# A change to a kernel

A Trainium2 kernel in Tile. Each change is traced through the code before it is run; then its result is given, and at the end why.

## The inputs

From the reference program:

~~~python
D_MODEL = 1024
BATCH = 1
SEQ = 512
DEPTH = 2
DEC_BATCH = 8
DEC_SEQ = 8
PAST_LEN = 2048
PAGE_SIZE = 128
N_EVEN = (DEPTH + 1) // 2
N_ODD = DEPTH // 2
RMS_EPS = 1e-6
D_FF = 4 * D_MODEL
D_A = D_MODEL // 2
DH_A = 64
H_A = D_A // DH_A
BRANCHES = ((128, 1), (512, 4), (2048, 16))
WINDOW = max(w for w, _ in BRANCHES)
ATTN_QBLK = 128
D_B = D_MODEL - D_A
CH_B = 16
G_B = D_B // CH_B
P_B = 64
D_INNER = 2 * D_MODEL
P_C = 64
H_C = D_INNER // P_C
G_C = 4
J_C = H_C // G_C
N_C = 128
CONV_K = 4
CONV_DIM = D_INNER + 2 * G_C * N_C
SSD_CHUNK = 128
kernel_name = 'hybrid_dilated_s5_ssd_decoder_step'
~~~

The reference program's inputs, by name, type and shape:

~~~text
x_prompt: float32 [1, 512, 1024]
x_sample: float32 [8, 8, 1024]
cache_k: float32 [1, 8, 2048, 8, 64]
cache_v: float32 [1, 8, 2048, 8, 64]
state_s5: float32 [1, 8, 32, 64, 2]
state_conv: float32 [1, 8, 3, 3072]
state_ssm: float32 [1, 8, 32, 64, 128]
norm_mix_pre: float32 [2, 1024]
norm_mix_post: float32 [2, 1024]
norm_mlp_pre: float32 [2, 1024]
norm_mlp_post: float32 [2, 1024]
w_mlp_up: float32 [2, 1024, 4096]
w_mlp_down: float32 [2, 4096, 1024]
w_in_even: float32 [1, 1024, 2048]
w_out_even: float32 [1, 1024, 1024]
s5_lambda_re: float32 [1, 32, 64]
s5_lambda_im: float32 [1, 32, 64]
s5_log_dt: float32 [1, 32]
s5_b_re: float32 [1, 32, 64, 16]
s5_b_im: float32 [1, 32, 64, 16]
s5_c_re: float32 [1, 32, 16, 64]
s5_c_im: float32 [1, 32, 16, 64]
s5_d: float32 [1, 32, 16]
s5_w_glu: float32 [1, 512, 512]
s5_b_glu: float32 [1, 512]
w_in_odd: float32 [1, 1024, 5152]
conv_w: float32 [1, 4, 3072]
conv_b: float32 [1, 3072]
dt_bias: float32 [1, 32]
a_log: float32 [1, 32]
d_skip: float32 [1, 32]
gnorm_w: float32 [1, 2048]
w_out_odd: float32 [1, 2048, 1024]
~~~

## The kernel

This version passes the check below. Parts that the changes do not touch are left out, as marked.

~~~python
import math
from contextlib import ExitStack
import numpy as np
import concourse.bass as bass
import concourse.tile as tile
from concourse import mybir
F32 = mybir.dt.float32
F32R = mybir.dt.float32r
ACTF = mybir.ActivationFunctionType
ALU = mybir.AluOpType
AX = mybir.AxisListType
PSUM = bass.MemoryType.PSUM
DRAM = bass.MemoryType.DRAM
D_MODEL, SEQ, DB, DS, PAST = 1024, 512, 8, 8, 2048
TS = DB * DS
T = SEQ + TS
HALF = T // 2
HV = ((0, HALF), (HALF, T))
D_FF = 4096
H_A, DH = 8, 64
G_B, P_B, CH = 32, 64, 16
NCH5 = DB + SEQ // 8
D_INNER, H_C, P_C, G_C, N_C = 2048, 32, 64, 4, 128
CONV_DIM = D_INNER + 2 * G_C * N_C
EPS = 1e-6
NEG = -1e30
SLOPES = np.power(2.0, -8.0 * np.arange(1, H_A + 1) / H_A).astype(np.float32)
KEYS = np.array([p for p in range(PAST - 512) if p % 16 < DS] + list(range(PAST - 512, PAST)))
NKT = len(KEYS) // 128
NKB = len(KEYS) // 256
MAGIC = 1.5 * 2.0 ** 23
TWO_PI_HI = 6.28125
TWO_PI_LO = 2.0 * math.pi - 6.28125
PI_LO = 3.1415925
def _log_count(d):
    d = np.asarray(d)
    c = ((d >= 0) & (d <= 128)).astype(np.int64)
    c += (d >= 0) & (d <= 512) & (d % 4 == 0)
    c += (d >= 0) & (d <= 2048) & (d % 16 == 0)
    return np.where(c > 0, np.log(np.maximum(c, 1)), NEG)
def _constants():
# ... lines 42 to 58 left out
    i16 = np.tile(np.eye(16), (8, 1))
# ... lines 60 to 76 left out
def _blocks(w):
    k, m = w.shape
    return w.reshape(k // 1024, 8, 128, m // 128, 128).transpose(3, 0, 2, 1, 4)
def host_inputs(x):
# ... lines 81 to 95 left out
    o["w_out_o"] = f("w_out_odd")[0].reshape(G_C, 4, 128, 4, 2, 128).transpose(0, 3, 2, 4, 1, 5)
    ck, cv = f("cache_k")[0][:, KEYS], f("cache_v")[0][:, KEYS]
    o["ck"] = ck.reshape(DB, NKB, 256, 4, 128).transpose(0, 1, 4, 3, 2)
    o["cv"] = cv.reshape(DB, NKB, 2, 128, 512).transpose(0, 1, 3, 2, 4)
    nw = np.stack([f(n) for n in ("norm_mix_pre", "norm_mix_post", "norm_mlp_pre", "norm_mlp_post")])
    o["normw"] = nw.reshape(8, 8, 128).transpose(2, 0, 1).reshape(128, 64)
# ... lines 102 to 111 left out
    col = lambda n: np.pad(np.tile(f(n)[0], 3), (0, 32))[:, None]
# ... lines 113 to 119 left out
OUTS = {
# ... lines 121 to 128 left out
def unpack(r):
# ... lines 130 to 134 left out
    s5 = r["s5"].reshape(2, P_B, 2, 16, 9).transpose(4, 3, 0, 1, 2).reshape(9, G_B, P_B, 2)
    cv = r["conv"].reshape(128, 24, 9, 3).transpose(2, 3, 1, 0).reshape(9, 3, CONV_DIM)
    sp = r["ssm_p"].transpose(0, 2, 1).reshape(1, 1, H_C, P_C, N_C)
    ss = r["ssm_s"].transpose(1, 0, 3, 2).reshape(1, DB, H_C, P_C, N_C)
    return (
        c(y[:SEQ].reshape(1, SEQ, D_MODEL)), c(y[SEQ:].reshape(DB, DS, D_MODEL)),
        c(k[:SEQ].reshape((1, 1, SEQ) + hd)), c(v[:SEQ].reshape((1, 1, SEQ) + hd)),
        c(s5[:1][None]), c(cv[:1][None]), c(sp),
        c(k[SEQ:].reshape((1, DB, DS) + hd)), c(v[SEQ:].reshape((1, DB, DS) + hd)),
        c(s5[1:][None]), c(cv[1:][None]), c(ss),
    )
def merge(streams, order, tc, up):
    for name in order:
        if up.get(name):
            with tc.high_priority(up[name]):
                next(streams[name], None)
        else:
            next(streams[name], None)
    for g in streams.values():
        for _ in g:
            pass
class _Squares:
    def __init__(self, k, n, ways="p", off=()):
        self.k, self.n, self.i, self.ways = k, n, 0, ways
        self.acc, self.off = {}, dict(off)
# ... lines 160 to 175 left out
    def rstd(self, n_feat, out=None):
        k = self.k
        ps = k.axps("rstd1")[:, :HALF]
        sums = list(self.acc.values())
        for i, s in enumerate(sums):
            k.last = k.nc.tensor.matmul(ps, k.ones, s, start=(i == 0), stop=(i == len(sums) - 1))
        r = out if out is not None else k.scratch("nr", 2)
        k.act(r, ps, ACTF.Ln, bias=k.eps, scale=1.0 / n_feat)
        k.act(r, r, ACTF.Exp, scale=-0.5)
        return r
class _Kernel:
    def __init__(self, tc, a, ctx):
        self.tc, self.nc, self.a, self.ctx = tc, tc.nc, a, ctx
        self.per = ctx.enter_context(tc.tile_pool(name="per", bufs=1))
        self.drp = ctx.enter_context(tc.tile_pool(name="drp", bufs=1, space=DRAM))
        self.hring = self.per, "h", 4
        self.late = None
        self.n = self.blocks = self.turn = 0
        self.share = SHARE_EVEN
        self.groups, self.pins, self.last = 0, [], None
        self.mx, self.spare = None, []
    def nm(self, s):
        self.n += 1
        return f"{s}_{self.n}"
    def banks(self, es, **bufs):
        self.ps_bufs = bufs
        self.psp = es.enter_context(self.tc.tile_pool(name=self.nm("ps"), bufs=1, space=PSUM, reuse_waits="tile"))
    def bank(self, kind, name):
        return self.psp.tile([128, 512], F32, tag=kind, name=self.nm(name), bufs=self.ps_bufs[kind])
    def mmps(self, name):
        return self.bank("mm", name)
    def axps(self, name):
        return self.bank("ax", name)
    def accps(self, name):
        return self.bank("acc", name)
    def dacps(self, name):
        return self.bank("dac", name)
    def trps(self, name):
        return self.bank("tr", name)
    def pick(self, ways, i):
        return {"m": self.mmps, "x": self.axps, "t": self.trps, "a": self.accps}[ways[i % len(ways)]]
    def block(self, src, shape, ring=None, cuts=1, queue=None):
        pool, tag, bufs = ring or (self.per, "w", NW)
        t = pool.tile([128, 1024], F32, tag=tag, name=self.nm("w"), bufs=bufs)
        if len(shape) == 2:
            v = t.rearrange("p (a b) -> p a b", a=shape[0])
        else:
            v = t.rearrange("p (a b c) -> p a b c", a=shape[0], b=shape[1])
        n = shape[0] // cuts
        for i in range(cuts):
            (queue or self.nc.sync).dma_start(v[:, i * n:i * n + n], src[:, i * n:i * n + n])
        return v
    def half_tile(self, ring, dt=F32):
        pool, tag, bufs = ring
        return pool.tile([128, 8, HALF], dt, tag=tag, name=self.nm(tag), bufs=bufs)
    def halves(self, ring):
        return [self.half_tile(ring) for _ in HV]
    def parts(self, ring=None):
        return self.half_tile(ring or self.hring, F32R), self.half_tile(ring or self.hring, F32R)
    def act(self, out, in_, func, **kw):
        return self.nc.scalar.activation(out, in_, func, **kw)
    def copy_a(self, out, in_, **kw):
        return self.nc.scalar.activation(out, in_, ACTF.Identity, **kw)
    def part_tiles(self):
        if self.spare:
            k = self.spare.pop(0)
            return [self.mx.tile([128, 4 * HALF], F32R, tag=f"at{k}{p}", name=self.nm("w" + p), bufs=1)[:, :1024]
                    .rearrange("p (a b) -> p a b", a=8) for p in "hl"]
        pool, bufs = self.wp
        return [pool.tile([128, 8, 128], F32R, tag="w" + p, name=self.nm("w" + p), bufs=bufs) for p in "hl"]
    def split_block(self, src, ring=None, cuts=1):
        raw = self.block(src, (8, 128), ring, cuts)
        hi, lo = self.part_tiles()
        self.blocks += 1
        by_dma = self.share and self.blocks % self.share == 0
        n = 8 // cuts
        for i in range(cuts):
            f = lambda t: t[:, i * n:i * n + n].rearrange("p a b -> p (a b)")
            self.copy_a(f(hi), f(raw))
            if by_dma:
                self.copy_a(f(lo), f(raw), scale=-1.0)
                self.nc.gpsimd.dma_start(f(lo), f(raw), accum_op=ALU.add)
            else:
                self.nc.vector.tensor_tensor(f(lo), f(raw), f(hi).bitcast(F32), ALU.subtract)
        return hi, lo
    def pin(self, place):
        if place:
            self.pins.append((self.groups + place[0], place[1], self.last.ins))
    def product(self, c, *args, **kw):
        with ExitStack() as es:
            for g, ch, ins in self.pins:
                if (g, ch) == (self.groups, c) or c == 0 and 0 < self.groups - g < 4:
                    es.enter_context(self.tc.issue_after(ins))
            self.nc.tensor.matmul(*args, **kw)
    def project3(self, *args):
        for _ in self.project3_steps(*args):
            pass
# ... lines 273 to 290 left out
    def split_into(self, hi, lo, t):
        self.copy_a(hi, t)
        self.nc.vector.tensor_tensor(lo, t, hi.bitcast(F32), ALU.subtract)
    def ln_exp_table(self):
        self.tc.keep_in_program_order(self.nc.scalar.preload_act_table_set("natural_log_exp_and_others"))
    def scratch(self, tag, bufs):
        if self.late is None:
            self.turn += 1
            pool, t, n = ((self.ea, "ap", NAP), (self.eb, "ds", NDS), (self.eb, "dpt", NDP))[self.turn % 3 if tag[0] == "n" else 0]
            return pool.tile([128, HALF], F32, tag=t, name=self.nm(tag), bufs=n)
        return self.late.tile([128, HALF], F32, tag=tag, name=self.nm(tag), bufs=bufs)
    def rstd(self, srcs, n_feat, out=None, ways="p", off=()):
        sums = _Squares(self, len(srcs), ways, off)
        for s in srcs:
            sums.add(s)
        return sums.rstd(n_feat, out)
    def nw(self, kind, layer, c):
        i = (kind * 2 + layer) * 8 + c
        return self.normw[:, i:i + 1]
    def scaled(self, out, in_, wcol, r):
        return self.nc.vector.scalar_tensor_tensor(out, in_, wcol, r, op0=ALU.mult, op1=ALU.mult)
# ... lines 312 to 325 left out
    def weighted(self, x, h, pre, c):
        wc = self.nw(*pre, c)
        self.copy_a(h[0][:, c, :], x[:, c, :], scale=wc)
        self.nc.vector.scalar_tensor_tensor(h[1][:, c, :], x[:, c, :], wc, h[0][:, c, :].bitcast(F32),
                                            op0=ALU.mult, op1=ALU.subtract)
    def normed(self, x, h, pre, r):
        for c in range(8):
            t = self.scratch("nht", 2)
            self.scaled(t, x[:, c, :], self.nw(*pre, c), r)
            self.split_into(h[0][:, c, :], h[1][:, c, :], t)
    def start(self):
        nc, per, a = self.nc, self.per, self.a
        self.ident = per.tile([128, 128], F32, name="ident")
        self.normw = per.tile([128, 64], F32, name="normw")
        self.ones = per.tile([128, 128], F32, name="ones")
        self.eps = per.tile([128, 1], F32, name="eps")
        nc.scalar.preload_act_table_set("natural_log_exp_and_others")
        nc.vector.memset(self.ones, 1.0)
        nc.vector.memset(self.eps, EPS)
    def even(self):
        nc, tc, a, per = self.nc, self.tc, self.a, self.per
        nB = 1280 + 256
        nE = nB + 17 + 64 + 16
        with ExitStack() as es:
            ep, ea, eb, ev = (es.enter_context(tc.tile_pool(name=n, bufs=1)) for n in ("ep", "ea", "eb", "ev"))
# ... lines 351 to 357 left out
            qk_tile = lambda n: ea.tile([128, 8, T], F32, tag="qk", name=n, bufs=1)
# ... lines 359 to 368 left out
            self.pe_ = ev.tile([128, 824], F32, name="pe_")
            nc.sync.dma_start(self.pe_, a["pe"][:, :824])
            self.ce = eb.tile([128, nE], F32, name="ce")
# ... lines 372 to 374 left out
            r0 = ev.tile([128, T], F32, name="r0")
# ... lines 376 to 382 left out
            vt = ep.tile([128, 4, 512], F32, name="vt")
            vs = eb.tile([64, 512], F32, name="vs")
            ud = self.drp.tile([8, 512, NCH5], F32, name="ud")
            tmp = {}
            def evac(m, hf, ps):
# ... lines 388 to 396 left out
                elif m < 12:
                    if hf == 0:
                        tmp[m] = ev.tile([128, T], F32, tag="vf", name=self.nm("vf"), bufs=NVF)
# ... lines 400 to 402 left out
                else:
                    if hf == 0:
                        tmp[m] = ev.tile([128, 8, NCH5], F32, tag="vf", name=self.nm("us"), bufs=NVF)
# ... lines 406 to 414 left out
            def v_tokens(i, vf):
                nc.scalar.dma_start(a["vT"][i], vf)
                ps = self.pick(PS_V, 0)("v_tokens")
                for t in range(4):
                    nc.tensor.transpose(ps[:, t * 128:t * 128 + 128], vf[:, t * 128:t * 128 + 128], self.ident)
                self.copy_a(vt[:, :, i * 128:i * 128 + 128], ps.rearrange("p (a b) -> p a b", a=4))
                ps = self.pick(PS_V, 1)("v_tokens")
                nc.tensor.transpose(ps[:64, :128], vf[:, SEQ:], self.ident)
                nc.vector.tensor_copy(vs[:, i * 128:i * 128 + 128], ps[:64, :128])
            one = lambda ms: [[(m, 0), (m, 1)] for m in ms]
            proj = lambda rounds: self.project3_steps(lambda m: w[m, 0], rounds, self.chunk(h), evac, ready, lambda m: (eb, "kv", NKV) if m in EARLY else None)
            rounds = [[(12, 0), (13, 0), (12, 1), (13, 1)]] + one(P_ORDER)
            ug = []
            def s5():
                u, gl = self.s5_load(ud)
                ug.append(gl)
                yield from self.s5(u, gl)
            pnew = eb.tile([TS, 4, 4, 32], F32, name="pnew")
            qbd = eb.tile([128, 4, 4, 2, 32], F32, name="qbd")
            nc.gpsimd.memset(qbd, 0.0)
            nc.sync.dma_start(self.ce[:, :nB], a["ce"][:, :nB])
            def sample():
                for b2 in range(2):
                    for e in range(2):
                        rows = slice(e * 64, e * 64 + 64)
                        col = 16 * b2 + 8 * e
                        for c in range(4):
                            nc.gpsimd.tensor_copy(qbd[rows, c, :, b2, col:col + 8],
                                                  qk[rows, c, SEQ:].rearrange("p (i b t) -> p b i t", b=2, t=8)[:, b2])
                for i in range(4):
                    yield from self.attn_sample(i, qk, qbd, pnew)
            def prompt():
                for c in range(4):
                    yield from self.attn_prompt(c, qk, vt)
            o = []
            def glu():
                o.extend(self.parts() for _ in HV)
                yield from self.s5_glu(ug[0], o)
            merge({"p": proj(rounds), "s": s5(), "d": sample(), "a": prompt(), "g": glu()}, MERGE, tc, UP)
            for hf in range(2):
                if hf:
# ... lines 456 to 459 left out
    def attn_prompt(self, c, qk, vt):
# ... lines 461 to 463 left out
        for e in range(2):
            strips.append(self.ep.tile([128, 512], F32, tag="strip", name=self.nm("strip"), bufs=2))
            nc.sync.dma_start(strips[e], a["strips"][2 * c + e])
        for qb in range(4):
            nk = (qb + 1) * 128
            pts = []
            for e in range(2):
# ... lines 471 to 473 left out
                p = self.ea.tile([128, 512], F32, tag="ap", name=self.nm("ap"), bufs=NAP)
                st = self.ep.tile([128, 3], F32, tag="ast", name=self.nm("ast"), bufs=4)
# ... lines 476 to 483 left out
                pt = self.ep.tile([128, 512], F32, tag="apt", name=self.nm("apt"), bufs=NPT)
# ... lines 485 to 496 left out
    def attn_sample(self, pair, qk, qbd, pnew):
# ... lines 498 to 500 left out
        st = self.eb.tile([128, 10], F32, tag="dst", name=self.nm("dst"), bufs=2)
        ss, widths = [], []
        nb = [0]
        def ring():
            nb[0] += 1
            ways = RINGS[pair]
            return {"k": (self.eb, "kv", NKV), "w": None, "h": (ev, "wh", NSE), "l": (ev, "wl", NSE)}[ways[nb[0] % len(ways)]]
        for i in range(nbank):
# ... lines 509 to 524 left out
            s = self.eb.tile([128, 512], F32, tag="ds", name=self.nm("ds"), bufs=NDS)
# ... lines 526 to 538 left out
        for i in range(nbank):
# ... lines 540 to 545 left out
            pt = self.eb.tile([128, 512], F32, tag="dpt", name=self.nm("dpt"), bufs=NDP)
# ... lines 547 to 557 left out
        for j in range(NKB):
            for b2 in range(2):
                vb = self.block(a["cv"][2 * pair + b2, j], (2, 512), ring())
                for i in range(2):
                    kt = 2 * j + i
# ... lines 563 to 568 left out
        on = self.eb.tile([128, 256], F32, tag="ds", name=self.nm("don"), bufs=NDS)
# ... lines 570 to 579 left out
    def attn_sample_new(self, qk, vs, pnew):
        ps = self.trps("attn_sample5")
        for c in range(4):
            self.nc.tensor.matmul(ps[:, c * 128:c * 128 + 128], vs[:, c * 128:c * 128 + 128],
                                  pnew[:, c].rearrange("p a b -> p (a b)"), start=True, stop=True)
        p5 = ps.rearrange("p (c b e t) -> p c b e t", c=4, b=8, e=2)
        for e in range(2):
            rows = slice(e * 64, e * 64 + 64)
            for c in range(4):
                out = qk[rows, c, SEQ:].rearrange("p (b t) -> p b t", t=8)
                self.nc.vector.tensor_tensor(out, out, p5[rows, c, :, e, :], ALU.add)
    def reduce_angle(self, t, k):
        v = self.nc.vector
        v.tensor_scalar(k, t, 1.0 / (2.0 * math.pi), MAGIC, ALU.mult, ALU.add)
        v.tensor_scalar(k, k, MAGIC, None, ALU.subtract)
        v.scalar_tensor_tensor(t, k, -TWO_PI_HI, t, op0=ALU.mult, op1=ALU.add)
        v.scalar_tensor_tensor(t, k, -TWO_PI_LO, t, op0=ALU.mult, op1=ALU.add)
        v.tensor_scalar(t, t, PI_LO, -PI_LO, ALU.min, ALU.max)
    def s5_small(self):
# ... lines 599 to 605 left out
        sm = lambda n, s: ev.tile([128] + s, F32, name=n)
# ... lines 607 to 613 left out
        ang = ev.tile([128, 2, 16, 17], F32, tag="q4", name="ang", bufs=NQ4)
        angk = ev.tile([128, 2, 16, 17], F32, tag="q4", name="angk", bufs=NQ4)
        kb = kvec.unsqueeze(1).to_broadcast([128, 16, 17])
        mag = ev.tile([128, 16, 17], F32, tag="q4", name="mag", bufs=NQ4)
# ... lines 618 to 646 left out
        b_in = ev.tile([128, 2, 16, 16], F32, tag="q4", name="b_in", bufs=NQ4)
        nc.sync.dma_start(b_in.rearrange("p r g c -> p (r g c)"), self.a["pe"][:, 824:])
        bb = sm("bb", [2, 16, 16])
        t2 = ev.tile([128, 16, 16], F32, tag="q4", name="t2", bufs=NQ4)
# ... lines 651 to 667 left out
    def s5_mats(self, qd):
# ... lines 669 to 672 left out
        cl = ev.tile([128, 2, 4, 9, 16], F32, tag="cl", name=self.nm("cl"), bufs=1)
# ... lines 674 to 676 left out
        t1 = t2 = ev.tile([128, 4, 9, 16], F32, tag="q4", name=self.nm("tmp"), bufs=NQ4)
# ... lines 678 to 684 left out
        bp = ev.tile([128, 2, 4, 8, 16], F32, tag="q4", name=self.nm("bp"), bufs=NQ4)
        tmp = ev.tile([128, 2, 512], F32, tag="q4", name=self.nm("tmp"), bufs=NQ4)
# ... lines 687 to 697 left out
        bct = ev.tile([128, 2, 512], F32, tag="bct", name=self.nm("bct"), bufs=1)
# ... lines 699 to 713 left out
        hs = ev.tile([128, 128], F32, tag="hs", name=self.nm("hs"), bufs=1)
        self.copy_a(hs, ps[:, :128])
        nc.vector.scalar_tensor_tensor(hs[:, 0:16], self.i16, self.s5d[:, qd:qd + 1], hs[:, 0:16], op0=ALU.mult, op1=ALU.add)
        hd = self.drp.tile([128, 128], F32, tag="hd", name=self.nm("hd"), bufs=2)
# ... lines 718 to 723 left out
        rot = ev.tile([128, 2, 4, 64], F32, tag="rot", name=self.nm("rot"), bufs=1)
        rk = ev.tile([128, 512], F32, tag="q4", name=self.nm("rk"), bufs=NQ4)
# ... lines 726 to 731 left out
        r8 = ev.tile([128, 4, 64], F32, tag="r8", name=self.nm("r8"), bufs=1)
# ... lines 733 to 735 left out
    def s5_load(self, ud):
        u = self.ev.tile([128, 32, NCH5], F32, name="u")
        gl = self.ea.tile([128, 4, 8, NCH5], F32, name="gl")
        for tau in range(8):
            self.nc.scalar.dma_start(u[tau * 16:tau * 16 + 16], ud[tau].rearrange("(g c) j -> c g j", c=16))
        return u, gl
    def s5(self, u, gl_):
        nc, ev, a = self.nc, self.ev, self.a
        tt, pt = nc.vector.tensor_tensor, nc.gpsimd.tensor_tensor
        for qd in range(4):
# ... lines 746 to 749 left out
            x = ev.tile([128, 2, 4, NCH5], F32, tag="s5x", name=self.nm("s5x"), bufs=1)
# ... lines 751 to 758 left out
            w = ev.tile([128, 4, 4, 64], F32, tag="q4", name=self.nm("w"), bufs=NQ4)
# ... lines 760 to 771 left out
            ss = ev.tile([128, 2, 4, NCH5 + 1], F32, tag="s5s", name=self.nm("s5s"), bufs=1)
# ... lines 773 to 785 left out
            q = ev.tile([128, 4, 4, 8], F32, tag="s5q", name=self.nm("s5q"), bufs=1)
# ... lines 787 to 795 left out
            ysb = ev.tile([NCH5, 8, 128], F32, tag="q4", name=self.nm("ysb"), bufs=NQ4)
# ... lines 797 to 838 left out
    def chunk(h):
        return lambda c, hf: (h[hf][0][:, c, :], h[hf][1][:, c, :])
    def out_proj_even(self, o, done):
        m = self.halves(self.mring)
        sums = [_Squares(self, 8, SQ_M[hf]) for hf in range(2)]
        w = self.a["w_out_e"]
        def evac(i, hf, ps):
            self.copy_a(m[hf][:, i, :], ps)
            sums[hf].add(m[hf][:, i, :])
            if i == 7:
                done(hf, m[hf], sums[hf])
        self.project3(lambda i: w[i, 0], self.rounds(range(8), last=TAIL), self.chunk(o), evac)
    def rounds(self, ms, first=0, last=0):
        ms = list(ms)
        n = len(ms) - last
        by_half = lambda t: [[(i, hf) for hf in range(2) for i in t]] if t else []
        return by_half(ms[:first]) + [[(i, 0), (i, 1)] for i in ms[first:n]] + by_half(ms[n:])
    def mlp(self, layer, h, r, mx, done):
# ... lines 857 to 860 left out
        e1 = [mx.tile([128, HALF], F32, tag=f"e1{i}", name=self.nm("e1"), bufs=1) for i in range(4)]
        for seg in range(4):
            last = seg == 3
            act = {k: [mx.tile([128, 4 * HALF], F32R, tag=f"a{k}{p}", name=self.nm(f"a{k}"), bufs=1)
# ... lines 865 to 868 left out
            def up(i, hf, ps):
                kh, j = divmod(i % 8, 4)
                t = m[0][:, i, :] if seg == 0 and hf == 0 else mx.tile([128, HALF], F32, tag="a2t", name=self.nm("a2t"), bufs=NC)
# ... lines 872 to 877 left out
                if not last and hf == 1:
                    sub = lambda o, a, b: nc.gpsimd.tensor_tensor(o, a, b, ALU.subtract)
                    if kh == 0:
                        t1 = keep["t1", j] = mx.tile([128, HALF], F32, tag="a2t", name=self.nm("a2t"), bufs=NC)
# ... lines 882 to 903 left out
            def down(i, hf, ps):
                out = m[hf][:, i, :]
                nc.vector.tensor_tensor(out, out, ps, ALU.add)
                sums[hf].add(out)
                if i == 7:
                    done(hf, m[hf], sums[hf])
            self.project3(lambda i: dn_w[i, seg], self.rounds(range(8), last=TAIL),
                          lambda c, hf: [p[:, c % 4, :] for p in act[names[c // 4, hf]]], down)
    def pair_parts(self, src, i, mx):
        nc = self.nc
        raw = self.block(src(2 * i), (8, 128)), self.block(src(2 * i + 1), (8, 128), (mx, "w2", 2))
        flat = lambda t, a: t[:, 4 * a:4 * a + 4, :].rearrange("p a b -> p (a b)")
        a11, a12, a21, a22 = [flat(w, a) for w in raw for a in range(2)]
        sums = [mx.tile([128, 8, 128], F32, tag="ws", name=self.nm("ws"), bufs=2) for _ in range(2)]
        s1, s2, s4, s3 = [flat(w, a) for w in sums for a in range(2)]
        out = {}
        def split(key, pieces):
            hi, lo = self.part_tiles()
            for a, (k, t) in enumerate(zip(key, pieces)):
                self.copy_a(flat(hi, a), t)
                nc.vector.tensor_tensor(flat(lo, a), t, flat(hi, a).bitcast(F32), ALU.subtract)
                out[k] = lambda c, hi=hi, lo=lo, a=a: (hi[:, 4 * a + c, :], lo[:, 4 * a + c, :])
# ... lines 926 to 944 left out
            kind = bank_of[p]
            if p in begin:
                banks[i, kind] = (self.dacps if i % 2 else self.accps)("pair") if kind == "b" else self.mmps("pair")
            ps = banks[i, kind][:, :HALF]
            for c in range(4):
                wh, wl = parts[i][p](c)
                xh, xl = [t[:, c, :] for t in act[right[p]]]
                go_on = dict(start=False, skip_group_check=p not in begin)
                nc.tensor.matmul(ps, wh, xh, **(dict(start=True) if p in begin and c == 0 else go_on), stop=False)
                nc.tensor.matmul(ps, wh, xl, **go_on, stop=False)
                nc.tensor.matmul(ps, wl, xh, **go_on, stop=c == 3)
            m11, m21, m12, m22 = [m[hf][:, 2 * i + k, :] for hf in range(2) for k in range(2)]
            name, out = {1: (0, e1[i]), 2: (11, m11), 6: (12, m12), 7: (22, m22), 4: (21, m21), 5: (22, m22), 3: (12, m12)}[p]
            if first and (i, name) not in seen:
                seen.add((i, name))
                self.copy_a(out, ps)
            else:
                nc.vector.tensor_tensor(out, out, ps, ALU.add)
    def odd(self, h, spill, done):
        nc, tc, a = self.nc, self.tc, self.a
        tt, v = nc.vector.tensor_tensor, nc.vector
        stt = nc.vector.scalar_tensor_tensor
        with ExitStack() as es:
            ol = es.enter_context(tc.tile_pool(name="ol", bufs=1, reuse_waits="tile"))
            od = es.enter_context(tc.tile_pool(name="od", bufs=1, reuse_waits="tile"))
            self.od = od
            self.wp = es.enter_context(tc.tile_pool(name="ow", bufs=1, side="right", reuse_waits="tile")), NSO
            self.share = SHARE_ODD
            po = ol.tile([128, 96 + 24 + 576 + 2 + 32], F32, name="po")
            co = od.tile([128, 128 + 64 + 4 + 32], F32, name="co")
            d0 = ol.tile([96, T], F32, tag="xs", name="d0", bufs=NXS)
            nc.sync.dma_start(po, a["po"])
            nc.sync.dma_start(co, a["co"][:, :228])
            nc.sync.dma_start(d0, a["co"][:96, 228:])
            self.mask_p, self.mask_s, self.blk = co[:, 0:128], co[:64, 128:192], co[:96, 192:196]
            self.pick4 = co[:, 196:228]
            cw = od.tile([128, 120], F32, name="cw")
            v.tensor_scalar(cw, po[:, 0:120], 0.5, None, ALU.mult)
            cst = po[:, 120:696].rearrange("p (m b k) -> p m b k", m=24, b=8)
            self.dsk, self.gnw = po[:, 698:714], po[:, 714:730]
            cvo = od.tile([128, 24, 27], F32, name="cvo")
            dtr = ol.tile([96, T], F32, tag="xs", name="dtr", bufs=NXS)
            xs, bc, raws, zs = {}, {}, {}, {}
            def conv_tile(m, raw, out):
                acc = od.tile([128, 600], F32, tag="cv", name=self.nm("cacc"), bufs=NCV)
                self.copy_a(acc, raw[:, 0:600], scale=cw[:, 4 * m:4 * m + 1], bias=cw[:, 96 + m:97 + m])
                for k in range(1, 4):
                    stt(acc, raw[:, k:k + 600], cw[:, 4 * m + k:4 * m + k + 1], acc, op0=ALU.mult, op1=ALU.add)
                th = od.tile([128, 600], F32, tag="cv", name=self.nm("cth"), bufs=NCV)
                self.act(th, acc, ACTF.Tanh)
                stt(out[:, 0:SEQ], th[:, 0:SEQ], 1.0, acc[:, 0:SEQ], op0=ALU.add, op1=ALU.mult)
                s_in = lambda t: t[:, 512:600].rearrange("p (b k) -> p b k", b=8)[:, :, 3:11]
                stt(out[:, SEQ:].rearrange("p (b t) -> p b t", b=8), s_in(th), 1.0, s_in(acc), op0=ALU.add, op1=ALU.mult)
            def raw_evac(m, hf, ps):
                lo, hi = HV[hf]
                if hf == 0:
                    raw = raws[m] = od.tile([128, 603], F32, tag="cv", name=self.nm("raw"), bufs=NCV)
                    nc.gpsimd.memset(raw[:, 0:3], 0.0)
                    nc.gpsimd.tensor_copy(raw[:, 515:603].rearrange("p (b k) -> p b k", b=8)[:, :, 0:3], cst[:, m])
                raw = raws[m]
                n = min(hi, SEQ) - lo
                self.copy_a(raw[:, 3 + lo:3 + lo + n], ps[:, :n])
                if hf:
                    smp = raw[:, 515:603].rearrange("p (b k) -> p b k", b=8)
                    self.copy_a(smp[:, :, 3:11], ps[:, n:].rearrange("p (b t) -> p b t", b=8))
                    nc.gpsimd.tensor_copy(cvo[:, m, 0:3], raw[:, 512:515])
                    nc.gpsimd.tensor_copy(cvo[:, m, 3:27].rearrange("p (b k) -> p b k", b=8), smp[:, :, 8:11])
                    return True
                return False
            def evac(mt, hf, ps):
                sl = slice(*HV[hf])
                if mt == 40:
                    v.tensor_scalar(dtr[:, sl], ps[:96], po[:96, 696:697], None, ALU.add)
                    return
                if mt < 16:
                    if mt not in zs:
                        zs[mt] = ol.tile([128, T], F32, tag="z", name=self.nm("z"), bufs=4)
                    th = od.tile([128, HALF], F32, tag="cv", name=self.nm("zth"), bufs=NCV)
                    self.act(th, ps, ACTF.Tanh, scale=0.5)
                    stt(zs[mt][:, sl], th, 1.0, ps, op0=ALU.add, op1=ALU.mult)
                    return
                m = mt - 16
                if not raw_evac(m, hf, ps):
                    return
                raw = raws.pop(m)
                if m < 16:
                    xs[m] = ol.tile([128, T], F32, tag="xs", name=self.nm("xs"), bufs=NXS)
                    conv_tile(m, raw, xs[m])
                else:
                    key = ("B" if m < 20 else "C", (m - 16) % 4)
                    bc[key] = od.tile([128, T], F32, tag=key[0], name=self.nm(key[0]), bufs=2)
                    conv_tile(m, raw, bc[key])
            w = a["w_in_o"]
            hc = self.chunk(h)
            src = lambda m: a["w_dt"][0, 0] if m == 40 else w[m, 0]
            def proj(mts):
                self.project3(src, self.rounds(mts), hc, evac)
            def dt_post():
                big = lambda n: ol.tile([96, T], F32, tag="z", name=self.nm(n), bufs=4)
                self.ln_exp_table()
                e, u = big("e"), big("u")
                stt(e, dtr, -1.0, dtr, op0=ALU.mult, op1=ALU.max)
                self.act(e, e, ACTF.Exp, scale=-1.0)
                v.tensor_scalar(u, e, 1.0, None, ALU.add)
                stt(e, u, -1.0, e, op0=ALU.add, op1=ALU.subtract)
                ln = big("ln")
                self.act(ln, u, ACTF.Ln)
                self.act(u, ln, ACTF.Exp, scale=-1.0)
                tt(e, e, u, ALU.mult)
                tt(ln, ln, e, ALU.subtract)
                stt(dtr, dtr, 0.0, ln, op0=ALU.max, op1=ALU.add)
                av = od.tile([96, 1], F32, name="av")
                self.act(av, po[:96, 697:698], ACTF.Exp)
# ... lines 1058 to 1062 left out
                stk = self.stk = od.tile([128, T], F32R, name="stk")
# ... lines 1064 to 1066 left out
                sel = self.sel = od.tile([128, 32], F32R, name="sel")
# ... lines 1068 to 1077 left out
                tt(tq[r], tq[r], dtr[r], ALU.mult)
                v.tensor_scalar(tq[64:96], acs[64:96], -1.0, None, ALU.mult)
                tok = self.tok = od.tile([128, 5, 96], F32, name="tok")
                ps = self.axps("dt_post1")
                for t in range(5):
                    n = 128 if t < 4 else 64
                    nc.tensor.transpose(ps[:n, t * 96:t * 96 + 96], tq[:, t * 128:t * 128 + n], self.ident[:96, :96])
                v.tensor_copy(tok[:, 0:4, :].rearrange("p a b -> p (a b)"), ps[:, :384])
                v.tensor_copy(tok[:64, 4, :], ps[:64, 384:480])
                tok3 = self.tok3 = od.tile([128, 2, 96], F32, name="tok3")
                ps = self.axps("dt_post3")
                t3 = self.times(tq, 96, 4)
                for q in range(2):
                    nc.tensor.transpose(ps[:, q * 96:q * 96 + 96], t3[:96, q], self.ident[:96, :96])
                v.tensor_copy(tok3.rearrange("p a b -> p (a b)"), ps[:, :192])
                grow = self.grow = od.tile([128, 2, 32], F32, name="grow")
                self.act(grow, tok3[:, :, 64:96], ACTF.Exp, scale=-1.0)
                tot = ol.tile([32, 32, 12], F32, tag="z", name="tot", bufs=4)
                idb = self.ident[:32, :32].unsqueeze(2)
                pa = acs[0:32, 0:SEQ].rearrange("p (c l) -> p c l", c=4)[:, :, 127]
                sa = acs[0:32, SEQ:].rearrange("p (b t) -> p b t", b=8)[:, :, 7]
                tt(tot[:, :, 0:4], pa.unsqueeze(1).to_broadcast([32, 32, 4]), idb.to_broadcast([32, 32, 4]), ALU.mult)
                tt(tot[:, :, 4:12], sa.unsqueeze(1).to_broadcast([32, 32, 8]), idb.to_broadcast([32, 32, 8]), ALU.mult)
                ps = self.axps("dt_post2")
                nc.tensor.matmul(ps[:, :384], self.ones[:32, :], tot.rearrange("p a b -> p (a b)"), start=True, stop=True)
                et = self.et = od.tile([128, 32, 12], F32, name="et")
                self.act(et.rearrange("p a b -> p (a b)"), ps[:, :384], ACTF.Exp)
            m = self.halves(self.mring)
            sums = [_Squares(self, 8, SQ_M[hf]) for hf in range(2)]
            def out_proj(g, gn, rounds):
                for mps, halves in rounds:
                    parts = {}
                    for hf in halves:
                        gh, gl = (gn[hf][:, 4 * i:4 * i + 4] for i in range(2))
                        for mp in mps:
                            if mp not in parts:
                                parts[mp] = self.split_block(a["w_out_o"][g, mp].rearrange("p m k n -> p (m k) n"))
                            wh, wl = parts[mp]
                            for m2 in range(2):
                                ps = self.mmps("out_proj")
                                out = ps[:, :HALF]
                                for k in range(4):
                                    c = 4 * m2 + k
                                    nc.tensor.matmul(out, wh[:, c, :], gh[:, k, :], start=(k == 0), stop=False)
                                    nc.tensor.matmul(out, wh[:, c, :], gl[:, k, :], start=False, stop=False)
                                    nc.tensor.matmul(out, wl[:, c, :], gh[:, k, :], start=False, stop=(k == 3))
                                dst = m[hf][:, 2 * mp + m2, :]
                                if g == 0:
                                    self.copy_a(dst, out)
                                else:
                                    tt(dst, dst, out, ALU.add)
                                if g == G_C - 1:
                                    sums[hf].add(dst)
                                    if 2 * mp + m2 == 7:
                                        done(hf, m[hf], sums[hf])
            x_tiles = lambda g: [16 + 4 * g + i for i in range(4)]
            lead = [40, 32, 36, 16, 17]
            ready = {m: self.split_block(src(m)) for m in lead[:NSO]}
            ow = self.wp
            with tc.tile_pool(name="ld", bufs=1, reuse_waits="tile") as ld:
                self.wp, self.share = (ld, len(lead) - NSO), SHARE_LEAD
                self.project3(src, self.rounds(lead, first=len(lead)), hc, evac, ready)
            self.oa = es.enter_context(tc.tile_pool(name="oa", bufs=1, reuse_waits="tile"))
            self.wp, self.share = ow, SHARE_ODD
            proj([18, 19])
            dt_post()
            both = [((mp,), (0, 1)) for mp in range(4)]
            by_half = [((mp,), (hf,)) for hf in range(2) for mp in range(4)]
            ssd = (None for g in range(G_C) for _ in self.ssd_group(
                g, bc.pop(("B", g)), bc.pop(("C", g)), [xs[4 * g + i] for i in range(4)]))
            gn, nth = {}, dict.fromkeys("sbxzago", 0)
            for part in ODD_ORDER:
                g = nth[part]
                nth[part] += 1
                if part == "s":
                    next(ssd, None)
                elif part == "b":
                    proj([33 + g, 37 + g])
                elif part == "x":
                    proj(x_tiles(g + 1))
                elif part == "z":
                    proj([4 * g + i for i in range(4)])
                elif part == "a":
                    self.gate([xs[4 * g + i] for i in range(4)], [zs.pop(4 * g + i) for i in range(4)])
                elif part == "g":
                    if g + 1 == G_C:
                        self.x = self.halves(self.hring)
                        for hf in range(2):
                            for c in range(8):
                                nc.sync.dma_start(self.x[hf][:, c, :], spill[c][:, slice(*HV[hf])])
                    gn[g] = self.gated_norm(g, [xs.pop(4 * g + i) for i in range(4)])
                elif part == "o":
                    out_proj(g, gn.pop(g), both if g + 1 < G_C else by_half)
            nc.scalar.dma_start(a["conv"], cvo)
    def times(self, t, n, k=3):
        t3 = self.oa.tile([128, 2, 128], F32, tag="t3", name=self.nm("t3"), bufs=NT3)
        self.nc.gpsimd.tensor_copy(
            t3[:n, :, :32 * k].rearrange("p q (k l) -> p q k l", k=k),
            t[:n, SEQ:].rearrange("p (q l) -> p q l", q=2).unsqueeze(2).to_broadcast([n, 2, k, 32]))
        return t3[:, :, :32 * k]
    def three(self, out, src, lo):
        self.copy_a(out, src)
        self.nc.vector.tensor_tensor(out[lo], src[lo], out[lo].bitcast(F32), ALU.subtract)
    def ssd_group(self, g, bt, ct, xg):
        nc, a, od = self.nc, self.a, self.od
        tok, et, stk, sel = self.tok, self.et, self.stk, self.sel
        tt, pt, v = nc.vector.tensor_tensor, nc.gpsimd.tensor_tensor, nc.vector
        stt = nc.vector.scalar_tensor_tensor
        hs = slice(8 * g, 8 * g + 8)
        cb = od.tile([128, 4, 128], F32, tag="cb", name=self.nm("cb"), bufs=1)
        cbs = od.tile([64, 64], F32, tag="cbs", name=self.nm("cbs"), bufs=1)
        ps = self.axps("ssd_group1")
        for c in range(4):
            sl = slice(c * 128, c * 128 + 128)
            nc.tensor.matmul(ps[:, sl], bt[:, sl], ct[:, sl], start=True, stop=True)
        tt(cb, ps.rearrange("p (c l) -> p c l", c=4), self.mask_p.unsqueeze(1).to_broadcast([128, 4, 128]), ALU.mult)
        ps = self.axps("ssd_group2")
        nc.tensor.matmul(ps[:64, :64], bt[:, SEQ:], ct[:, SEQ:], start=True, stop=True)
        tt(cbs, ps[:64, :64], self.mask_s, ALU.mult)
        ps = self.axps("ssd_group3")
        for c in range(4):
            nc.tensor.transpose(ps[:, c * 128:c * 128 + 128], bt[:, c * 128:c * 128 + 128], self.ident)
        btk = od.tile([128, 4, 128], F32, tag="btk", name=self.nm("btk"), bufs=1)
        self.copy_a(btk.rearrange("p a b -> p (a b)"), ps)
        b3 = od.tile([96, 2, 128], F32R, tag="b3", name=self.nm("b3"), bufs=1)
        bms = self.oa.tile([96, 2, 4, 128], F32R, tag="bms", name=self.nm("bms"), bufs=1)
# ... lines 1204 to 1211 left out
        xws = self.oa.tile([96, 2, 512], F32R, tag="xws", name=self.nm("xws"), bufs=1)
        x3 = [self.times(xg[i], 128) for i in range(4)]
        for q in range(2):
# ... lines 1215 to 1217 left out
            t = self.oa.tile([128, 512], F32, tag="t2", name=self.nm("xw3"), bufs=NT2)
# ... lines 1219 to 1222 left out
        xd = self.oa.tile([128, 5, 512], F32, tag="xd", name=self.nm("xd"), bufs=1)
        st = self.oa.tile([128, 3, 512], F32, tag="st", name=self.nm("st"), bufs=1)
        fin = self.oa.tile([128, 512], F32, tag="t2", name=self.nm("fin"), bufs=NT2)
        for c in range(5):
# ... lines 1227 to 1235 left out
            xw = self.oa.tile([128, 512], F32, tag="t2", name=self.nm("xw"), bufs=NT2)
# ... lines 1237 to 1252 left out
        ms = self.oa.tile([64, 8, 64], F32, tag="t2", name=self.nm("ms"), bufs=NT2)
# ... lines 1254 to 1264 left out
        for q in range(2):
            hbs = []
            off = self.axps("ssd_group12")
            for c in range(4):
                hb = self.oa.tile([128, 512], F32, tag="hb", name=self.nm("hb"), bufs=NHB)
# ... lines 1270 to 1273 left out
            yo = self.oa.tile([128, 512], F32, tag="t2", name=self.nm("yo"), bufs=NT2)
            tt(yo.rearrange("p (h d) -> p h d", h=8), off.rearrange("p (h d) -> p h d", h=8),
               self.grow[:, q, 8 * g:8 * g + 8].unsqueeze(2).to_broadcast([128, 8, 64]), ALU.mult)
            for c in range(4):
# ... lines 1278 to 1280 left out
                hn = self.oa.tile([128, 512], F32, tag="t2", name=self.nm("hn"), bufs=NT2)
# ... lines 1282 to 1288 left out
        for i in range(4):
# ... lines 1290 to 1292 left out
            for e in range(2):
# ... lines 1294 to 1296 left out
                mt = self.oa.tile([128, 4, 128], F32, tag="t2", name=self.nm("mt"), bufs=NT2)
# ... lines 1298 to 1302 left out
                ce = self.oa.tile([128, 512], F32, tag="t2", name=self.nm("ce_"), bufs=NT2)
# ... lines 1304 to 1320 left out
    def gate(self, xg, zg):
        for hf in range(2):
            sl = slice(*HV[hf])
            for x, z in zip(xg, zg):
                self.nc.vector.scalar_tensor_tensor(x[:, sl], x[:, sl], 0.5, z[:, sl], op0=ALU.mult, op1=ALU.mult)
    def gated_norm(self, g, xg):
        gn = []
        self.ln_exp_table()
        for hf in range(2):
            sl = slice(*HV[hf])
            r = self.rstd([x[:, sl] for x in xg], D_INNER // G_C, ways=SQ_G)
            gn.append(self.half_tile(self.xring, F32R))
            for i in range(4):
                t = xg[i][:, sl]
                self.scaled(t, t, self.gnw[:, 4 * g + i:4 * g + i + 1], r)
                self.split_into(gn[hf][:, i, :], gn[hf][:, 4 + i, :], t)
        return gn
    def run(self):
# ... lines 1339 to 1342 left out
        late = self.late = self.ctx.enter_context(tc.tile_pool(name="late", bufs=1, reuse_waits="tile"))
# ... lines 1344 to 1348 left out
        xd = self.drp.tile([8, 128, T], F32, name="xd")
        h, r = [], []
        def to_mlp(layer, ring=(None, None)):
            h.clear()
            r.clear()
            def done(hf, m, sums):
                h.append(self.parts(ring[hf]))
                x = self.x[hf]
                self.add_normed(m, sums, hf, (1, layer), lambda c: self.weighted(x, h[hf], (2, layer), c))
                r.append(self.rstd([x[:, c, :] for c in range(8)], D_MODEL, out=self.scratch("nht", 2), ways=SQ_X[hf]))
                self.pin(PINS[1][hf])
            return done
        def to_odd(hf, m, sums):
            x = self.x[hf]
            pre = _Squares(self, 8, SQ_P[hf])
            self.add_normed(m, sums, hf, (3, 0), lambda c: pre.add(x[:, c, :]))
            h2.append(self.parts())
            r2 = pre.rstd(D_MODEL)
            self.pin(PINS[2][hf])
            self.normed(x, h2[hf], (0, 1), r2)
            for c in range(8):
                nc.scalar.dma_start(xd[c][:, slice(*HV[hf])], self.x[hf][:, c, :])
        def to_end(hf, m, sums):
            def out(c):
                (nc.scalar if c % 2 else nc.sync).dma_start(a["yT"][c][:, slice(*HV[hf])], self.x[hf][:, c, :])
            self.add_normed(m, sums, hf, (3, 1), out)
        def mlp_pools(es):
            mx = es.enter_context(tc.tile_pool(name=self.nm("mx"), bufs=1, reuse_waits="tile"))
            self.mx = mx
            self.wp = es.enter_context(tc.tile_pool(name=self.nm("mw"), bufs=1, reuse_waits="tile")), NS
            return mx
# ... lines 1380 to 1389 left out
EVEN_BANKS = dict(mm=3, ax=2, tr=1, acc=1, dac=1)
LATE_BANKS = dict(mm=3, ax=2, tr=1, acc=1, dac=1)
NW = 2
D_FIRST = 66.0
P_ORDER = (14, 15, 0, 1, 2, 3, 4, 5, 6, 7, 8, 9, 10, 11)
N_WARM = 11
UP = {}
CUTS = (2, 2)
SQ_V = ((), ())
PINS = ((None, None), (None, None), (None, None))
PIN = 0
NACC = 2
NSQ = 2
POOL_ADD = (1, 4, 7)
SQ_0 = ("pv", "pv")
SQ_M = ("p", "pv")
SQ_X = ("p", "p")
SQ_P = ("pv", "pv")
SQ_G = "pv"
NS = 5
NSE = 2
NSO = 2
NHB = 4
SHARE_ODD = 3
SHARE_LEAD = 0
SHARE_EVEN = 0
POOL_CB = (3, 7)
NXS = 8
ODD_ORDER = "sssssssbxzagsssssssbxzaogsssssssbxzasogsssssszaogo"
NQ4 = 3
NAP = 3
NDS = 3
NDP = 3
NTM = 1
RINGS = ("k", "k", "k", "k")
NKV = 5
NVF = 2
EARLY = (14, 15, 0, 1, 2, 3, 4, 5, 6, 7)
NPT = 3
PS_DS = ("x", "x", "x", "x")
PS_S = "m"
PS_T = "t"
PS_V = "x"
PS_D = "t"
GLU_Q = 1
PS_Y = "at"
NC = 8
PAIR_STEPS = [(0, 1), (0, 5), (0, 2), (0, 6), (0, 3), (0, 7)]
# ... lines 1438 to 1440 left out
TAIL = 8
NCV = 6
NT2 = 5
NT3 = 5
LEAD = 8
def _schedule():
    t = [("p", 2.95 * i) for i in range(24)]
    for c in range(4):
        t += [("p", V_T0 + V_DT * c), ("p", V_T0 + V_DT * c + 0.1)]
        t += [("a", A_T0 + A_DT * (c + i / 4) + 0.2) for i in range(4)]
    t += [("s", S_T0 + S_DT * i) for i in range(29)]
    t += [("d", D_FIRST + 0.1 * i if i < 2 else D_T0 + D_DT * i) for i in range(37)]
    t += [("g", G_T0 + G_DT * i) for i in range(8)]
    return "".join(n for n, _ in sorted(t, key=lambda z: z[1]))
# ... lines 1455 to 1459 left out
MERGE = _schedule()
def build(tc, aps):
    with ExitStack() as ctx:
        _Kernel(tc, aps, ctx).run()
def kernel(**inputs):
    import concourse.bacc as bacc
    from concourse.bass_utils import run_bass_kernel_spmd
    arrays = host_inputs(inputs)
    nc = bacc.Bacc("TRN2", target_bir_lowering=False, num_devices=1, dynamic_dma_scratch_size=1024)
    aps = {n: nc.dram_tensor(f"in_{n}", v.shape, F32, kind="ExternalInput").ap() for n, v in arrays.items()}
    for n, s in OUTS.items():
        aps[n] = nc.dram_tensor(f"out_{n}", s, F32, kind="ExternalOutput").ap()
    with tile.TileContext(nc, schedule_with_timeline_sim=True) as tc:
        build(tc, aps)
    r = run_bass_kernel_spmd(nc, [{f"in_{n}": v for n, v in arrays.items()}], core_ids=[0])
    return unpack({n: r.results[0][f"out_{n}"] for n in OUTS})
~~~

## The check

Each version is built for the chip and then run in the instruction-level simulator with its race detector on. The run must end, and the outputs must be finite and agree with the reference within bounds. A version can fail by a data race, a semaphore race, a deadlock, NaN or inf, wrong values, a read of memory that it has not written, or a refusal by the build. The simulator fills memory that was never written with NaN and refuses most reads of bytes that still belong to an earlier tile. Tile gives a tile its slot at its first write; tiles of one tag take their slots in the order in which the code first writes them, while other ready work may be reordered; a deadlock over slots is found when the kernel is built.

## Change 1, to the kernel above

~~~diff
--- before.py
+++ after.py
@@ -998,7 +998,8 @@
             def raw_evac(m, hf, ps):
                 lo, hi = HV[hf]
                 if hf == 0:
-                    raw = raws[m] = od.tile([128, 603], F32, tag="cv", name=self.nm("raw"), bufs=NCV)
+                    raw = raws[m] = (ld.tile([128, 603], F32, name=self.nm("raw")) if m + 16 in lead[5:] else
+                                     od.tile([128, 603], F32, tag="cv", name=self.nm("raw"), bufs=NCV))
                     nc.gpsimd.memset(raw[:, 0:3], 0.0)
                     nc.gpsimd.tensor_copy(raw[:, 515:603].rearrange("p (b k) -> p b k", b=8)[:, :, 0:3], cst[:, m])
                 raw = raws[m]
@@ -1131,7 +1132,7 @@
                                     if 2 * mp + m2 == 7:
                                         done(hf, m[hf], sums[hf])
             x_tiles = lambda g: [16 + 4 * g + i for i in range(4)]
-            lead = [40, 32, 36, 16, 17]
+            lead = [40, 32, 36, 16, 17, 18, 19]
             ready = {m: self.split_block(src(m)) for m in lead[:NSO]}
             ow = self.wp
             with tc.tile_pool(name="ld", bufs=1, reuse_waits="tile") as ld:
@@ -1139,7 +1140,6 @@
                 self.project3(src, self.rounds(lead, first=len(lead)), hc, evac, ready)
             self.oa = es.enter_context(tc.tile_pool(name="oa", bufs=1, reuse_waits="tile"))
             self.wp, self.share = ow, SHARE_ODD
-            proj([18, 19])
             dt_post()
             both = [((mp,), (0, 1)) for mp in range(4)]
             by_half = [((mp,), (hf,)) for hf in range(2) for mp in range(4)]
~~~

### Trace

1. The diff, hunk by hunk.
 - `raw_evac`: for `m + 16 in lead[5:]` the raw tile `[128, 603]` F32 comes from pool `ld` without a `tag`; otherwise from `od` tag `cv` as before.
 - `lead` grows from five to seven entries, `[40, 32, 36, 16, 17, 18, 19]`; `len(lead) - NSO`, the weight depth in `ld`, goes from 3 to 5.
 - `proj([18, 19])` after `oa` opens is removed.

2. Names. `raw_evac` reads `ld` and `lead`, both locals of `odd` bound further down. The first call comes from `self.project3(...)` inside the `with`, after both are bound, so the closure finds them. `lead[5:]` is `[18, 19]`, so the branch is taken for m = 2 and 3. Could it be taken after `ld` closes? Later calls pass mts 20 to 31 (`x_tiles(g + 1)`, three times), 33 to 35, 37 to 39, and z tiles below 16, which return before `raw_evac`. None is 18 or 19, so a closed pool is never used.

3. Rounds. `rounds(lead, first=7)` has n = 7 and gives two lists: seven (i, 0), then seven (i, 1). All weights must live through both. Two pairs are in `ready` from `ow` (NSO = 2), and five pairs fit `ld` with bufs 5, so 2 + 5 = 7. `project3_steps` is left out; the call sites show rounds of eight (`TAIL = 8`), so a list of seven is not by itself longer than any other.

4. Slots of `cv`, six in all. First half: 40 writes `dtr`; 32, 36, 16, 17 take raw slots 1 to 4; 18 and 19 take `ld` tiles. Second half: (32, 1) completes raw 16, and its `acc` and `th` take slots 5 and 6. For (36, 1), `acc` needs raw 16's slot, freed by work already earlier in the code (conv and `cvo` copies), and `th` takes the first `acc`'s slot once its `stt` calls end. For (18, 1), the raw is in `ld` and `acc`, `th` reuse retired slots. Six raws in `cv` would have left nothing for `acc`; only four are there. No cycle appears.

5. Do the two untagged tiles in `ld` share one slot? They are both live from (19, 0) to (18, 1), so with one slot and `bufs=1` the raw of 19 would have to wait for the release of 18's. The default tag needs care, because it may follow a variable name. `sm = lambda n, s: ev.tile([128] + s, F32, name=n)` has no tag and one call site for several tiles, which points to the given name as key. `self.nm("raw")` yields a new name each call, so two slots follow. This rests on that reading of the builder.

6. Bytes per partition. `ld`: five hi and five lo of 8·128·4 = 4096 give 40960; two raws of 2412, padded to 2432, give 4864; sum 45824. `oa`, opened after `ld` closes, has at least t3 5·1024, bms 4096, xws 4096, xd 10240, st 6144, t2 5·2048, hb 4·2048 = 48128. `ol`, `od` and `ow` surround both. `ld` is 2304 bytes below the printed part of `oa`, so the peak does not move on these lines.

7. Written bytes of an `ld` raw. GpSimd writes 0:3 and the first three of each 11 in 515:603. The first half writes 3:291; the second has n = 512 − 288 = 224, so 291:515, then 8×8 into positions 3 to 10. All 603 columns are covered before `conv_tile`. The Trainium skill bars GpSimd from PSUM; here it touches SBUF only, while ScalarE reads PSUM.

8. Reuse by `oa`. The raw tiles are now accessed by Pool, ACT and DVE. `project3` drains its generator inside the `with`, so the conv reads and `cvo` copies are traced before `ld` closes, and an `oa` tile on the raws' bytes must wait on their releases under `reuse_waits="tile"`. No access to `ld` follows.

9. Other effects. `xs`: `d0`, `dtr`, xs[0] to xs[3] use six of eight before `dt_post`, the same count and order. `B` and `C` are unchanged. `SHARE_LEAD = 0` selects the VectorE subtract for blocks 18 and 19, the same value as the DMA route. `cvo` columns 2 and 3 are written before the final DMA.

10. Weighing. No certain fault emerges. The riskiest new access is the pair of simultaneously live `ld` raws, closed by the unique `self.nm("raw")`; second is space, closed by 45824 against 48128. The forecast is a pass.

Verdict before the run: it passes the check (chance of passing: 83 in 100).

### Result

The version passed the check. It also gave the right result on a Trainium2 chip.

## Why change 1 passed

A near version deadlocked:

~~~text
DeadlockException: Deadlock detected!
Tile h_2078_14070 (needed by I-14072, InstDMACopy from kernel.py::1166) is waiting for a slot of tag 'h' of pool 'per' (bufs=4); all of that tag's slots are held by h_1165_8319, h_1166_8320, h_1203_8641, h_1204_8642.
Tile cacc_1254_9014 (needed by I-9015, InstActivation from kernel.py::238) is waiting for a slot of tag 'cv' of pool 'od' (bufs=6); all of that tag's slots are held by raw_1225_8779, raw_1230_8814, raw_1235_8849, raw_1240_8884, raw_1245_8919, raw_1250_8954.
[cut]
~~~

From that version to this one:

~~~diff
--- before.py
+++ after.py
@@ -999,5 +999,6 @@
                 lo, hi = HV[hf]
                 if hf == 0:
-                    raw = raws[m] = od.tile([128, 603], F32, tag="cv", name=self.nm("raw"), bufs=NCV)
+                    raw = raws[m] = (ld.tile([128, 603], F32, name=self.nm("raw")) if m + 16 in lead[5:] else
+                                     od.tile([128, 603], F32, tag="cv", name=self.nm("raw"), bufs=NCV))
                     nc.gpsimd.memset(raw[:, 0:3], 0.0)
                     nc.gpsimd.tensor_copy(raw[:, 515:603].rearrange("p (b k) -> p b k", b=8)[:, :, 0:3], cst[:, m])
~~~

The riskiest place is tag `cv` of pool `od`, with `NCV = 6` slots. `self.rounds(lead, first=len(lead))` runs all seven first halves before any second half. Each conv tile allocates its raw at `hf == 0`, and it stays live until `conv_tile` after `hf == 1`. `lead` holds six conv tiles: 32, 36, 16, 17, 18 and 19; 40 goes to `dtr`.

The near version drew all six raws from `cv`. Its message lists exactly six holders, `raw_1225_8779` to `raw_1250_8954`, with `cacc_1254_9014` waiting. `acc` is the first tile `conv_tile` needs, and a raw is released only after later reads in that conv, so the wait closes on itself. The entry for tag `h` is likely downstream; the message does not link the two.

Here the expression `if m + 16 in lead[5:]` sends the raws of 18 and 19 to `ld`. Four raws stay in `cv`, which leaves one slot for `acc` and one for `th`. After the first conv, its slots return and the rest proceed. The kernel before the change also held four, since its `lead` ended at 17 and `proj([18, 19])` ran later, one tile at a time.

The deciding rule, that a tile waits until its tag has a free slot, comes from the message; the counts come from the code.

The trace in hindsight. The forecast was right. Step 4 decided it: four raws leave two `cv` slots, and "Six raws in `cv` would have left nothing for `acc`" is precisely what the near version's message shows. Step 3 is false in its count of lists: `by_half` wraps its comprehension in one outer list, so `rounds(lead, first=7)` gives a single list of fourteen pairs, the seven (i, 0) first, and `TAIL = 8` gives a list of sixteen, not eight. The order of the halves, on which step 4 rests, is unchanged, and fourteen is still below sixteen. The byte recount agrees: 45824 bytes for the `ld` tiles, 48128 for the printed `oa` tiles, 2304 between them.

Step 5 rested on a guess about the default key of an untagged tile. The pass fits a slot each for the two `ld` raws, but does not by itself show the key: whether one shared slot would deadlock is not shown by a run. Step 3 leaned on the left-out `project3_steps`, and step 6 on a partial list of `oa`; the pass settles that the build found room and weight slots.

To carry over. When more tiles are put through a round that finishes all first halves before any second half, count the buffers held across the halves and check that the tag still has slots for the temporaries that release them. If some are moved to another pool, check that the pool is open for every use and that tiles live together get separate slots.
